# A change to a kernel

A Trainium2 kernel in Tile. Each change is traced through the code before it is run; then its result is given, and at the end why.

## The inputs

From the reference program:

~~~python
D_MODEL = 1024
BATCH = 1
SEQ = 1024
DEPTH = 2
N_EVEN = (DEPTH + 1) // 2
N_ODD = DEPTH // 2
Q_BLOCK = 128
RMS_EPS = 1e-6
NEG_INF = -1e30
FOX_HEADS = 8
FOX_HEAD_DIM = 64
FOX_WIDTH = FOX_HEADS * FOX_HEAD_DIM
FORGET_BIAS_MEAN = 3.0
MLA_HEADS = 8
MLA_NOPE_DIM = 64
MLA_ROPE_DIM = 32
MLA_V_DIM = 64
MLA_Q_RANK = 384
MLA_KV_RANK = 256
ROPE_THETA = 10000.0
EVEN_IN_WIDTH = 3 * FOX_WIDTH + FOX_HEADS + MLA_Q_RANK + MLA_KV_RANK + MLA_ROPE_DIM
EVEN_MIX_WIDTH = FOX_WIDTH + MLA_HEADS * MLA_V_DIM
DIFF_HEADS = 8
DIFF_HEAD_DIM = 64
DIFF_V_DIM = 2 * DIFF_HEAD_DIM
ODD_IN_WIDTH = 4 * DIFF_HEADS * DIFF_HEAD_DIM + DIFF_HEADS * DIFF_V_DIM
ODD_MIX_WIDTH = DIFF_HEADS * DIFF_V_DIM
D_FF = 2816
CONV_WIDTH = 3
kernel_name = 'hybrid_fox_mla_diffattn_convffn_trunk'
_drawn_inputs = setup_inputs
def setup_inputs(seed: int = 0) -> dict:
    key = jax.random.key(seed)
    ks = jax.random.split(key, 23)
    f32 = jnp.float32
    def nrm(k, shape, scale):
        return jax.random.normal(k, shape, f32) * scale
    def gain(k, shape):
        return 1.0 + nrm(k, shape, 0.1)
    return {
        'x': nrm(ks[0], (BATCH, SEQ, D_MODEL), 1.0),
        'norm_mix_pre': gain(ks[1], (DEPTH, D_MODEL)),
        'norm_mix_post': gain(ks[2], (DEPTH, D_MODEL)),
        'norm_ffn_pre': gain(ks[3], (DEPTH, D_MODEL)),
        'norm_ffn_post': gain(ks[4], (DEPTH, D_MODEL)),
        'even_w_in': nrm(ks[5], (N_EVEN, D_MODEL, EVEN_IN_WIDTH), D_MODEL ** -0.5),
        'even_b_forget': FORGET_BIAS_MEAN + nrm(ks[6], (N_EVEN, FOX_HEADS), 0.5),
        'even_q_norm': gain(ks[7], (N_EVEN, MLA_Q_RANK)),
        'even_w_uq': nrm(ks[8], (N_EVEN, MLA_Q_RANK, MLA_HEADS * (MLA_NOPE_DIM + MLA_ROPE_DIM)), MLA_Q_RANK ** -0.5),
        'even_kv_norm': gain(ks[9], (N_EVEN, MLA_KV_RANK)),
        'even_w_ukv': nrm(ks[10], (N_EVEN, MLA_KV_RANK, MLA_HEADS * (MLA_NOPE_DIM + MLA_V_DIM)), MLA_KV_RANK ** -0.5),
        'even_w_out': nrm(ks[11], (N_EVEN, EVEN_MIX_WIDTH, D_MODEL), EVEN_MIX_WIDTH ** -0.5),
        'odd_w_in': nrm(ks[12], (N_ODD, D_MODEL, ODD_IN_WIDTH), D_MODEL ** -0.5),
        'odd_lambda_q1': nrm(ks[13], (N_ODD, DIFF_HEAD_DIM), 0.1),
        'odd_lambda_k1': nrm(ks[14], (N_ODD, DIFF_HEAD_DIM), 0.1),
        'odd_lambda_q2': nrm(ks[15], (N_ODD, DIFF_HEAD_DIM), 0.1),
        'odd_lambda_k2': nrm(ks[16], (N_ODD, DIFF_HEAD_DIM), 0.1),
        'odd_subln': gain(ks[17], (N_ODD, DIFF_V_DIM)),
        'odd_w_out': nrm(ks[18], (N_ODD, ODD_MIX_WIDTH, D_MODEL), ODD_MIX_WIDTH ** -0.5),
        'ffn_w_up': nrm(ks[19], (DEPTH, D_MODEL, 2 * D_FF), D_MODEL ** -0.5),
        'ffn_conv_w': nrm(ks[20], (DEPTH, CONV_WIDTH, D_FF), CONV_WIDTH ** -0.5),
        'ffn_conv_b': nrm(ks[21], (DEPTH, D_FF), 0.02),
        'ffn_w_down': nrm(ks[22], (DEPTH, D_FF, D_MODEL), D_FF ** -0.5),
    }
def setup_inputs(seed=0):
    import zlib
    import numpy as np
    out = dict(_drawn_inputs(seed))
    spreads = {}
    factors = {'odd_lambda_k1': 2.951, 'ffn_conv_b': 3.415, 'odd_lambda_k2': 3.269}
    for name, (base, spread) in spreads.items():
        noise = np.random.default_rng([zlib.crc32(name.encode()), seed]).standard_normal(out[name].shape)
        drawn = base * np.exp(spread * noise) if base else spread * noise
        out[name] = jnp.asarray(drawn.astype(out[name].dtype))
    for name, factor in factors.items():
        out[name] = (out[name] * factor).astype(out[name].dtype)
    return out
~~~

## The kernel

This version passes the check below. Parts that the changes do not touch are left out, as marked.

~~~python
import math
from contextlib import ExitStack
from itertools import chain
import concourse.bass as bass
import concourse.tile as tile
from concourse import mybir
from concourse.masks import make_identity
from concourse._compat import with_exitstack
F32 = mybir.dt.float32
F32R = mybir.dt.float32r
I32 = mybir.dt.int32
BF16 = mybir.dt.bfloat16
AF = mybir.ActivationFunctionType
ALU = mybir.AluOpType
PSUM = bass.MemoryType.PSUM
DRAM = bass.MemoryType.DRAM
P = 128
S = 1024
D = 1024
KT = 8
FF = 2816
NF = 22
NP = 11
TAIL = 5
FOX_DENSE = (21, 21, 16, 16, 21, 21, 5, 13)
DIFF_DENSE = (29, 31, 28, 32, 30, 30, 28, 25)
GRAIN = 1
LAG = 8
NA = 2
PP = 1
WU = 16
VB = ("mm", "mm", "S", "S") * 2
LV = 1
AH = (1, 1)
VT = "Q"
SB = 4
P2T = "mm"
MLA_DENSE = (8, 8, 6, 6, 6, 7, 18, 18)
HALF = 512
EPS = 1e-6
BIG = 3.0e38
LAMBDA_INIT = 0.8 - 0.6 * math.exp(-0.3)
MLA_SCALE = 96.0 ** -0.5
C_CW = 0
C_CB = 132
C_SUB = 176
C_QN = 177
C_KVN = 180
C_BF = 182
NCOL = 183
def R(ap):
    return ap.bitcast(F32R)
@with_exitstack
def trunk(ctx: ExitStack, tc: tile.TileContext, a: dict):
    nc = tc.nc
    sb = ctx.enter_context(tc.tile_pool(name="sb", bufs=1))
    ps = ctx.enter_context(tc.tile_pool(name="ps", bufs=1, space=PSUM))
    dr = ctx.enter_context(tc.tile_pool(name="dr", bufs=1, space=DRAM))
    BUFS = dict(X=14, Q=18, T=6, raw=2, WL=8)
    SHAPE = dict(X=[P, 4, HALF], Q=[P, HALF], T=[P, 1024], raw=[P, 1024], WL=[P, HALF])
    cnt = [0]
    def nm(s):
        cnt[0] += 1
        return f"{s}{cnt[0]}"
    def buf(tag, name):
        return sb.tile(SHAPE[tag], F32, tag=tag, name=nm(name), bufs=BUFS[tag])
    PB = dict(S=2, mm=2, tr=3, pv=1)
    def bank(tag, n=HALF):
        return ps.tile([P, n], F32, tag=tag, name=nm("ps" + tag), bufs=PB[tag])
    def small(n, tag, bufs=SB):
        return sb.tile([P, n], F32, tag=tag, name=nm(tag), bufs=bufs)
    def ostage(name, n=256, bufs=1):
        return sb.tile([P, n], F32, tag="os" + name, name=nm("os" + name), bufs=bufs)
    ident = sb.tile([P, P], F32, tag="ident", name="ident")
    make_identity(nc, ident)
    ones = sb.tile([P, P], F32, tag="ones", name="ones")
    nc.vector.memset(ones, 1.0)
    epsc = sb.tile([P, 1], F32, tag="eps", name="eps")
    nc.vector.memset(epsc, EPS)
    cols = sb.tile([P, NCOL], F32, tag="cols", name="cols")
    maskd = sb.tile([P, P], F32, tag="maskd", name="maskd")
    warm = sb.tile([P, 1], F32, tag="warm", name="warm")
    nc.scalar.activation(warm, epsc, AF.Sqrt)
    clock = bank("pv", 256)
    for _ in range(WU):
        nc.tensor.matmul(clock[:, :P], ones, ones, start=True, stop=True)
    xd = [a["x"]] + [dr.tile([S, D], F32, tag=f"xd{i}", name=f"xd{i}") for i in range(3)] + [a["out"]]
    cn_d = dr.tile([5, P, S], F32, tag="cn_d", name="cn_d")
    kr_d = dr.tile([2, 32, S], F32, tag="kr_d", name="kr_d")
    cr_d = dr.tile([2, S], F32, tag="cr_d", name="cr_d")
    ck_d = dr.tile([8, S], F32, tag="ck_d", name="ck_d")
    oT_d = [dr.tile([2, 8, P, S], F32, tag=f"oT{i}", name=f"oT{i}") for i in range(2)]
    u_d = [{n: dr.tile([NP, P, HALF], F32, tag=f"u{n}{i}", name=f"u{n}{i}") for n in ("A11", "A12", "A22", "S1", "S2", "S3", "S4")}
           for i in range(2)]
    def split(raw, hi, lo, lo_eng=nc.gpsimd):
        nc.scalar.copy(R(hi), raw)
        lo_eng.tensor_tensor(R(lo), raw, hi, ALU.subtract)
    def wload(src, n, tag="WL", cw=HALF, lo_eng=nc.gpsimd):
        raw = buf("raw", "wraw")
        nc.sync.dma_start(raw[:, :n], src)
        res = []
        for c in range(0, n, cw):
            w = min(cw, n - c)
            hi, lo = buf(tag, "whi"), buf(tag, "wlo")
            split(raw[:, c:c + w], hi[:, :w], lo[:, :w], lo_eng)
            res.append((hi, lo))
        return res
    pace = dict(after=None, last=None, spent=0.0)
    behind = mybir.DependencyInfo(mybir.DependencyClass.NoSync, mybir.DependencyReason.DATA)
    def mm3(out, prods, first, last):
        n = len(prods)
        for j, (l, r) in enumerate(prods):
            ins = nc.tensor.matmul(out, R(l), R(r), start=first and j == 0, stop=last and j == n - 1).ins
            pace["spent"] += r.shape[-1] / 2400.0
            pace["last"] = ins
            if pace["after"] is not None:
                tc.add_manual_dep(ins, pace["after"].name, behind, reason="pace")
                pace["after"] = None
    def hl(w, x):
        (wh, wl), (xh, xl) = w, x
        return [(wh, xh), (wh, xl), (wl, xh)]
    def rstd_col(ss, scale, which):
        v, r, s = (small(1, n + which) for n in ("cv", "rr", "cs"))
        nc.scalar.activation(s, ss, AF.Sqrt, bias=epsc, scale=scale)
        nc.vector.tensor_scalar(v, ss, -0.5 * scale, -0.5 * EPS, ALU.mult, ALU.add)
        nc.vector.reciprocal(r, s)
        nc.vector.scalar_tensor_tensor(v, r, r, v, ALU.mult, ALU.mult)
        nc.vector.scalar_tensor_tensor(r, v, 1.5, r, ALU.add, ALU.mult)
        return r
    def rstd_newton(ss, scale, out, eps=None):
        n = ss.shape[1]
        v = small(8, "rv", 2)[:, :n]
        s = small(8, "rs", 2)[:, :n]
        if eps is None:
            nc.vector.tensor_scalar(v, ss, scale, EPS, ALU.mult, ALU.add)
        else:
            nc.vector.scalar_tensor_tensor(v, ss, scale, eps, ALU.mult, ALU.add)
        nc.vector.tensor_scalar(s.bitcast(I32), v.bitcast(I32), 1, None, ALU.arith_shift_right)
        nc.vector.tensor_scalar(out.bitcast(I32), s.bitcast(I32), -1.0, float(0x5F3759DF), ALU.mult, ALU.add)
        for _ in range(3):
            nc.vector.tensor_tensor(s, out, out, ALU.mult)
            nc.vector.tensor_tensor(s, s, v, ALU.mult)
            nc.vector.tensor_scalar(s, s, -0.5, 1.5, ALU.mult, ALU.add)
            nc.vector.tensor_tensor(out, out, s, ALU.mult)
    def gain_bc(src, t):
        nc.sync.dma_start(t, src.partition_broadcast(P))
        return t
    def xq_pair(tag):
        if tag == "T":
            return buf("T", "xr"), buf("T", "xn")
        xq = buf("X", "xq")
        return tuple(xq[:, 2 * i:2 * i + 2, :].rearrange("p a c -> p (a c)") for i in range(2))
    def x_load(m, xi, xq):
        nc.sync.dma_start(xq[0], xd[xi][m * P:(m + 1) * P, :])
    def post_early(n, src, g_post, junk):
        ss = small(1, "sse", 8)
        nc.scalar.activation(junk, src, AF.Square, accum_out=ss)
        nc.gpsimd.tensor_tensor(src, src, g_post[:, n * HALF:(n + 1) * HALF], ALU.mult)
        return ss
    def post_late(m, n, src, sse, early, g_post, xi, xq, pool, cut=False):
        xr, xn = xq
        cs, ce = (slice(i * HALF, (i + 1) * HALF) for i in (n, 1 - n))
        ss = small(1, "ssl")
        nc.scalar.activation(xn[:, cs], src, AF.Square, accum_out=ss)
        nc.vector.tensor_tensor(ss, ss, sse, ALU.add)
        r = rstd_col(ss, 1.0 / D, "post")
        nc.vector.scalar_tensor_tensor(xn[:, cs], src, r, g_post[:, cs], ALU.mult, ALU.mult)
        (nc.gpsimd if pool else nc.vector).tensor_tensor(xr[:, cs], xr[:, cs], xn[:, cs], ALU.add)
        nc.vector.scalar_tensor_tensor(xr[:, ce], early, r, xr[:, ce], ALU.mult, ALU.add)
        for c in (ce, cs) if cut else (slice(0, D),):
            nc.sync.dma_start(xd[xi + 1][m * P:(m + 1) * P, c], xr[:, c])
    def pre_norm_a(xq, g):
        xr, xn = xq
        ss = small(1, "ss1")
        nc.scalar.activation(xn, xr, AF.Square, accum_out=ss)
        r = rstd_col(ss, 1.0 / D, "pre")
        nc.vector.scalar_tensor_tensor(xn, xr, r, g, ALU.mult, ALU.mult)
    def pre_norm_b(xq, evac):
        xn = xq[1]
        for kg in range(2):
            tp = bank("tr")
            for k in range(4):
                nc.tensor.transpose(tp[:, k * P:(k + 1) * P], xn[:, (kg * 4 + k) * P:(kg * 4 + k + 1) * P], ident)
            evac(kg, tp.rearrange("p (k t) -> p k t", k=4))
    def hT_evac(hT, m):
        half, mo = m // 4, (m % 4) * P
        def go(kg, tv):
            if (half, kg, 0) not in hT:
                for j in range(2):
                    hT[half, kg, j] = buf("X", "hT")
            hi = hT[half, kg, 0][:, :, mo:mo + P]
            lo = hT[half, kg, 1][:, :, mo:mo + P]
            nc.scalar.copy(R(hi), tv)
            nc.vector.tensor_tensor(R(lo), tv, hi, ALU.subtract)
        return go
    def hk(hT, half, k, ts=slice(0, HALF)):
        return tuple(hT[half, k // 4, j][:, k % 4, ts] for j in range(2))
    def projT(w, hT, half, nk=KT, M=P, tag="mm"):
        out = bank(tag)
        for k in range(nk):
            wk = tuple(t[:, (k % 4) * M:(k % 4 + 1) * M] for t in w[k // 4])
            mm3(out[:M], hl(wk, hk(hT, half, k)), k == 0, k == nk - 1)
            if k % GRAIN == GRAIN - 1 and k < nk - 1:
                yield
        return out
    marks, ready = [], set()
    def run(g):
        while True:
            try:
                next(g)
            except StopIteration as e:
                return e.value
    def named(name, g):
        yield from g
        ready.add(name)
    def until(dense, *names):
        while not ready.issuperset(names):
            next(dense)
    def weave(head, dense, budget):
        spent = 0.0
        for part in head:
            marks.append(pace["last"])
            while spent < part * budget:
                t0, last = pace["spent"], pace["last"]
                pace["after"] = marks[-1 - LAG] if len(marks) > LAG else None
                end = next(dense, "end") == "end"
                pace["after"], pace["last"] = None, last
                spent += pace["spent"] - t0
                if end:
                    budget = 0.0
    def qk_pair(res, wq, wk, hT, qscale=0.125, steps=(("q", 1), ("q", 0), ("k", 1), ("k", 0))):
        res += [dict(q={}, x={}, k={}) for _ in range(2)]
        src, scales, w = dict(q=wq, k=wk), dict(q=qscale, k=1.0), {}
        for n, half in steps:
            scale = scales[n]
            if n not in w:
                w[n] = wload(src[n], 1024)
            o = yield from projT(w[n], hT, half)
            ta, tb = buf("Q", "qa"), buf("Q", "qb")
            nc.scalar.activation(R(ta[0:64]), o[0:64], AF.Copy, scale=scale)
            nc.scalar.activation(R(tb[64:128]), o[64:128], AF.Copy, scale=scale)
            nc.vector.scalar_tensor_tensor(R(ta[64:128]), o[0:64], scale, ta[0:64], ALU.mult, ALU.subtract)
            nc.vector.scalar_tensor_tensor(R(tb[0:64]), o[64:128], scale, tb[64:128], ALU.mult, ALU.subtract)
            res[0][n][half], res[1][n][half] = ta, tb
            for r in res if n == "q" else []:
                x = buf("Q", "qx")
                nc.sync.dma_start(x[0:64], r["q"][half][64:128])
                nc.sync.dma_start(x[64:128], r["q"][half][0:64])
                r["x"][half] = x
            yield
    def qk2(r, i, half, w):
        qs = slice((i % 4) * P, (i % 4 + 1) * P)
        k = r["k"][half][:, :w]
        return [(r["q"][i // 4][:, qs], k), (r["x"][i // 4][:, qs], k)]
    def scores(prods, i, t, bias, scale=-1.0, diag=None):
        W = (i + 1) * P
        mn = None
        for half in range(0, i // 4 + 1):
            c0, c1 = half * HALF, min(W, (half + 1) * HALF)
            sp = bank("S")
            mm3(sp[:, :c1 - c0], prods(half, c1 - c0), True, True)
            parts = [(c0, c1, bias)]
            if diag is not None and c1 == W:
                parts = [(c0, i * P, bias)] * (c0 < i * P) + [(i * P, W, diag)]
            for d0, d1, bb in parts:
                m2 = small(1, "mn")
                nc.vector.tensor_tensor_reduce(t[:, d0:d1], sp[:, d0 - c0:d1 - c0], bb[:, d0:d1], scale,
                                               BIG if mn is None else mn, ALU.add, ALU.min, m2)
                mn = m2
        return mn
    def softmax_exp(t, W, mn, l=None):
        l = small(1, "l") if l is None else l
        nc.scalar.activation(t[:, :W], t[:, :W], AF.Exp, bias=mn, scale=-1.0, accum_out=l)
        r = small(1, "linv")
        nc.vector.reciprocal(r, l)
        return r
    PTQ = {i: sb.tile([P, HALF], F32, tag=f"pt{i}", name=f"pt{i}") for i in range(2)}
    ptc = [0]
    def pt_slot():
        ptc[0] = (ptc[0] + 1) % 3
        if ptc[0] == 2:
            return PTQ[0], PTQ[1]
        q = PTQ["t"]
        return q[:, 2 * ptc[0], :], q[:, 2 * ptc[0] + 1, :]
    def p_transpose(pts, i0, kb):
        tp = bank("tr")
        first = {}
        c = 0
        for b in (kb, kb + 1):
            for qi in (0, 1):
                if b <= i0 + qi:
                    nc.tensor.transpose(tp[:, c:c + P], pts[qi][:, b * P:(b + 1) * P], ident)
                    first.setdefault(b, (c, qi))
                    c += P
        ph, pl = pt_slot()
        nc.scalar.copy(R(ph[:, :c]), tp[:, :c])
        nc.vector.tensor_tensor(R(pl[:, :c]), tp[:, :c], ph[:, :c], ALU.subtract)
        out = []
        for b in (kb, kb + 1):
            c0, qi = first[b]
            n = (2 - qi) * P
            out.append((b, ph[:, c0:c0 + n], pl[:, c0:c0 + n], qi * P))
        return out
    def pv64(pts, i0, vcols, up, oT, k, done):
        ov = bank("pv", 256)
        nb = i0 + 2
        for kb in range(0, nb, 2):
            for (b, hi, lo, c0) in p_transpose(pts, i0, kb):
                mm3(ov[:, c0:256], [(vcols(b), hi), (vcols(b), lo)], b == 0, b == nb - 1)
                done += (256 - c0) / 9216
            if kb + 2 < nb:
                yield done
        a0, b0 = (64, 0) if up else (0, 64)
        o = ostage("o", bufs=2)
        h, l = ostage("h"), ostage("l")
        ra, rb = slice(a0, a0 + 64), slice(b0, b0 + 64)
        nc.scalar.copy(o[ra], ov[rb])
# ... lines 318 to 320 left out
        qs = slice(i0 * P, i0 * P + 256)
        nc.sync.dma_start(oT[0, k, ra, qs], h[ra])
        nc.sync.dma_start(oT[1, k, ra, qs], l[ra])
        yield done
        return done
    ones_r = R(ones)
    def wo_load(w_src, k0, n, put):
        res = []
        for k in range(0, 4, 2):
            raw = buf("raw", "woraw")
            nc.sync.dma_start(raw.rearrange("p (k c) -> p k c", k=2),
                              w_src[k0 + k:k0 + k + 2, :, n * HALF:(n + 1) * HALF].rearrange("k p c -> p k c"))
            for i in range(2):
                hi, lo = put(k + i)
                split(raw[:, i * HALF:(i + 1) * HALF], hi, lo, nc.gpsimd if i else nc.vector)
                res.append((hi, lo))
        return res
    def oT_load(oT, kg, m):
        ts = []
        for j in range(2):
            t = buf("WL", "ot")
            nc.sync.dma_start(t.rearrange("p (k c) -> p k c", k=4),
                              oT[j, 4 * kg:4 * kg + 4, :, m * P:(m + 1) * P].rearrange("k p c -> p k c"))
            ts.append(t)
        return ts
    def wo_quads(w_src, k0, n):
        q = [buf("X", "wo") for _ in range(2)]
        return wo_load(w_src, k0, n, lambda k: (q[0][:, k, :], q[1][:, k, :]))
    def out_first(w_src, oT, part):
        w = [wo_quads(w_src, 0, n) for n in range(2)]
        for m in range(7, -1, -1):
            ot = oT_load(oT, 0, m)
            for n in range(2):
                if (m // 4, n) not in part:
                    part[m // 4, n] = buf("X", "opart")
                o = bank("mm")
                for k in range(4):
                    mm3(o, hl(tuple(t[:, k * P:(k + 1) * P] for t in ot), w[n][k]), k == 0, k == 3)
                    if k < 3:
                        yield
                nc.scalar.copy(part[m // 4, n][:, m % 4, :], o)
                yield
    def out_second(w_src, oT, part, fin_0, fin_e, fin_a, fin_b, ahead):
        w = [wo_load(w_src, 4, 0, lambda k: (buf("Q", "woh"), buf("Q", "wol"))), wo_quads(w_src, 4, 1)]
        ot = {m: oT_load(oT, 1, m) for m in (7, 6, 5)}
        fin_0(7)
        for m in range(7, -1, -1):
            if m >= 3:
                ot[m - 3] = oT_load(oT, 1, m - 3)
            if m:
                fin_0(m - 1)
            rows = []
            for n in range(2):
                o = bank("S" if n == 0 else "mm")
                r = part[m // 4, n][:, m % 4, :]
                for k in range(4):
                    mm3(o, hl(tuple(t[:, k * P:(k + 1) * P] for t in ot[m]), w[n][k]), k == 0, k == 3)
                nc.vector.tensor_tensor(r, r, o, ALU.add)
                rows.append(r)
                if n == 0:
                    fin_e(m, 0, r)
            fin_a(m, 1, rows[1], rows[0])
            if m == 0:
                ahead(0)
            if m < 7:
                fin_b(m + 1)
        ahead(1)
        fin_b(0)
    def ffn_in_evac(B, m):
        mo = (m % 4) * P
        def part(n, j=None):
            if n not in B:
                B[n] = [buf("X", n) for _ in range(1 if j is None else 2)]
            return B[n][j or 0][:, :, mo:mo + P]
        def tsplit(n, src):
            hi, lo = part(n, 0), part(n, 1)
            nc.scalar.copy(R(hi), src)
            nc.gpsimd.tensor_tensor(R(lo), src, hi, ALU.subtract)
        def psplit(n, tv):
            hi, lo = part(n, 0), part(n, 1)
            nc.scalar.copy(R(hi), tv)
            nc.vector.tensor_tensor(R(lo), tv, hi, ALU.subtract)
        def go(kg, tv):
            if m >= 4:
                b12 = part("T1f")
                if kg == 0:
                    nc.scalar.copy(b12, tv)
                else:
                    t3 = buf("WL", "t3")
                    t3v = t3.rearrange("p (k t) -> p k t", k=4)
                    nc.vector.tensor_tensor(t3v, tv, b12, ALU.subtract)
                    psplit("B22", tv)
                    tsplit("T3", t3v)
            elif kg == 0:
                t1 = part("T1f")
                nc.vector.tensor_tensor(t1, t1, tv, ALU.subtract)
                psplit("B11", tv)
                tsplit("T1", t1)
            else:
                psplit("B21", tv)
        return go
    def ffn_in_sums(B):
        t2 = B["T1f"][0]
        t4 = [buf("T", "t4f") for _ in range(2)]
        fl = lambda q, c: q[:, 2 * c:2 * c + 2, :].rearrange("p a c -> p (a c)")
        B["T2"] = [buf("X", "T2") for _ in range(2)]
        for c, eng in ((0, nc.vector), (1, nc.gpsimd)):
            t = fl(t2, c)
            eng.tensor_tensor(t, fl(B["B22"][0], c), t, ALU.subtract)
            eng.tensor_tensor(t, t, fl(B["B22"][1], c), ALU.add)
            split(t, fl(B["T2"][0], c), fl(B["T2"][1], c), eng)
        for c, eng in ((0, nc.vector), (1, nc.gpsimd)):
            eng.tensor_tensor(t4[c], fl(B["B21"][0], c), fl(t2, c), ALU.subtract)
            eng.tensor_tensor(t4[c], t4[c], fl(B["B21"][1], c), ALU.add)
        B["T4"] = [buf("X", "T4") for _ in range(2)]
        for c, eng in ((0, nc.vector), (1, nc.gpsimd)):
            split(t4[c], fl(B["T4"][0], c), fl(B["T4"][1], c), eng)
        return B
    def ffn_up(layer, H):
        prepped = {}
        def prep(f):
            rg, rv = buf("raw", "wg"), buf("raw", "wv")
            nc.sync.dma_start(rg, a["ffn_up"][layer, f, 0])
            nc.sync.dma_start(rv, a["ffn_up"][layer, f, 1])
            a11, a12, a21, a22 = rg[:, :HALF], rg[:, HALF:], rv[:, :HALF], rv[:, HALF:]
            s1, s2, s3, s4 = (buf("WL", "s") for _ in range(4))
            A = {}
            def sp(n, src, eng):
                hi, lo = buf("Q", n + "h"), buf("Q", n + "l")
                split(src, hi, lo, eng)
                A[n] = (hi, lo)
# ... lines 452 to 463 left out
        def prod(tag, A, B):
            o = bank(tag)
            for k in range(4):
                mm3(o, hl(tuple(t[:, k * P:(k + 1) * P] for t in A), tuple(t[:, k, :] for t in B)), k == 0, k == 3)
            return o
        def col(tap, f):
            c = C_CW + (layer * 3 + tap) * NF + f
            return cols[:, c:c + 1]
        def run_a(f):
            A = prepped[f]
            return prod("S", A["S4"], H["B22"]), prod("tr", A["S3"], H["T3"])
        def run_b(f, p3, p7):
            A = prepped.pop(f)
# ... lines 477 to 498 left out
        def spill(g, y1, y2):
            a11, a21, a12, a22 = y1[:, :HALF], y1[:, HALF:], y2[:, :HALF], y2[:, HALF:]
            t1, t2, t3, t4 = (buf("WL", "us") for _ in range(4))
            nc.gpsimd.tensor_tensor(t1, a21, a22, ALU.add)
            nc.gpsimd.tensor_tensor(t2, t1, a11, ALU.subtract)
            nc.gpsimd.tensor_tensor(t3, a11, a21, ALU.subtract)
            nc.gpsimd.tensor_tensor(t4, a12, t2, ALU.subtract)
            for n, t in (("A11", a11), ("A12", a12), ("A22", a22), ("S1", t1), ("S2", t2), ("S3", t3), ("S4", t4)):
                nc.sync.dma_start(u_d[layer][n][g], t)
# ... lines 508 to 533 left out
        for i, f in enumerate(order):
# ... lines 535 to 540 left out
            if i + 2 < NF:
                prep(order[i + 2])
    def ffn_down(layer, fin_e, fin_a, fin_b):
        wd = a["ffn_down"][layer]
        t3q = [buf("X", "dT") for _ in range(3)]
        t3 = lambda g: t3q[g // 4][:, g % 4, :]
        def bload(k, j, g, n):
            raw = buf("T", "wdraw")
            nc.sync.dma_start(raw[:, :n * HALF].rearrange("p (g c) -> p g c", g=n),
                              wd[k * NP + g:k * NP + g + n, :, j * HALF:(j + 1) * HALF].rearrange("g p c -> p g c"))
            return [raw[:, i * HALF:(i + 1) * HALF] for i in range(n)]
        def comb(dst, x, y, op):
            for d, xx, yy in zip(dst, x, y):
                nc.vector.tensor_tensor(d, xx, yy, op)
            return dst
# ... lines 556 to 572 left out
            def mul(mt, g, t):
                ah, al, bh, bl = t
                ms = slice(mt * P, (mt + 1) * P)
                mm3(banks[mt], hl((ah[:, ms], al[:, ms]), (bh, bl)), g == 0, g == NP - 1)
# ... lines 577 to 635 left out
    def xq_load(m):
        xq = xq_pair("X")
        nc.sync.dma_start(xq[0], xd[0][m * P:(m + 1) * P, :])
        return xq
# ... lines 640 to 655 left out
    def v_evac(V, m, o):
        half = m // 4
        for g in range(2):
            if (g, half) not in V:
                V[g, half] = buf("X", "V")
            vv = V[g, half][:, m % 4, :].rearrange("p (h c) -> p h c", h=4)
            ov = o[:, g * 256:(g + 1) * 256].rearrange("p (h c) -> p h c", h=4)
            nc.scalar.copy(R(vv[:, :, 0:64]), ov)
            nc.vector.tensor_tensor(R(vv[:, :, 64:128]), ov, vv[:, :, 0:64], ALU.subtract)
# ... lines 665 to 677 left out
    for half in range(2):
# ... lines 679 to 707 left out
        sc = bank("mm", 8)
# ... lines 709 to 728 left out
    def vblk(V, h):
        return lambda b: V[h // 4, b // 4][:, b % 4, (h % 4) * P:(h % 4 + 1) * P]
    def fox_head(h, r):
        nk = biasq[:, h % 2, :]
        nc.sync.dma_start(nk, ck_d[h].partition_broadcast(P))
        done = 0.0
        for j in (3, 2, 1, 0):
            pts = []
            for i in (2 * j, 2 * j + 1):
                W = (i + 1) * P
# ... lines 739 to 749 left out
    def projC(w, half, k0, nk, tag="mm"):
        out = bank(tag)
        for k in range(nk):
            mm3(out, hl(tuple(t[:, k * P:(k + 1) * P] for t in w), tuple(M["c"](k0 + k, half, j) for j in range(2))), k == 0, k == nk - 1)
        return out
# ... lines 755 to 759 left out
        rs = {}
# ... lines 761 to 778 left out
        for half in range(2):
# ... lines 780 to 789 left out
    def mla_v(g):
        wvm = wload(a["ukv_v"][g], 512)
        if True:
            for half in range(2):
                V = buf("X", "Vm")
                vm[g, half] = V
                for mp in range(2):
                    o = bank("mm")
                    for mi in range(2):
                        ms = slice((2 * mp + mi) * P, (2 * mp + mi + 1) * P)
                        for k in range(2):
                            mm3(o[:, mi * 256:(mi + 1) * 256],
                                hl(tuple(M["c"](3 + k, half, j)[:, ms] for j in range(2)),
                                   tuple(t[:, k * 256:(k + 1) * 256] for t in wvm[0])), k == 0, k == 1)
                    for mi in range(2):
# ... lines 805 to 809 left out
    def mla_qk(p):
        res = mqk[p]
        for n, src, k0, nk in (("q", a["uq"][p], 0, 3), ("k", a["ukv_k"][p], 3, 2)):
            w = wload(src, nk * P)[0]
            for half in (1, 0):
                cs = slice(half * HALF, (half + 1) * HALF)
                o = projC(w, half, k0, nk)
                for b, (rs, r0) in enumerate(((slice(0, 64), 64), (slice(64, 128), 32))):
                    t = [buf("Q", "mq") for _ in range(2)]
                    nc.scalar.copy(R(t[0][rs]), o[rs])
                    nc.vector.tensor_tensor(R(t[1][rs]), o[rs], t[0][rs], ALU.subtract)
                    h = 2 * p + b
                    for j in range(2):
                        if b:
                            nc.gpsimd.memset(t[j][0:32], 0.0)
                        if n == "q":
                            for y in range(2):
                                nc.sync.dma_start(t[j][r0 + 16 * y:r0 + 16 * y + 16], M["yr"][y][16 * h:16 * h + 16, 2 * half + j, :])
                        else:
                            nc.sync.dma_start(t[j][r0:r0 + 32], kr_d[j, :, cs])
                    res[b][n][half] = t
# ... lines 831 to 842 left out
    def mla_head(h, r):
        K = 96 if h % 2 == 0 else 128
        done = 0.0
        for j in (3, 2, 1, 0):
            pts = []
            for i in (2 * j, 2 * j + 1):
                W = (i + 1) * P
                t = buf("T", "t")
                qs = slice((i % 4) * P, (i % 4 + 1) * P)
                mn = scores(lambda half, w: hl(tuple(x[:K, qs] for x in r["q"][i // 4]), tuple(x[:K, :w] for x in r["k"][half])),
                            i, t, tmask[:, (7 - i) * P:], -MLA_SCALE)
                li = softmax_exp(t, W, mn)
                nc.gpsimd.tensor_scalar(t[:, :W], t[:, :W], li, 1.0, ALU.mult, ALU.mult)
                pts.append(t)
                done += W / 9216
                yield done
            done = yield from pv64(pts, 2 * j, vblk(vm, h), h % 2, oT_d[0], 4 + h // 2, done)
    part = {}
    dense = chain(named("v1", mla_v(1)), *(named(f"m{p}", mla_qk(p)) for p in range(1, 4)),
                  out_first(a["e_out"], oT_d[0], part))
    ready.add("m0")
    for h in range(8):
        until(dense, f"m{h // 2}", *(["v1"] if h == 4 else []))
        weave(mla_head(h, mqk[h // 2][h % 2]), dense, MLA_DENSE[h])
    def mixer_end(layer, w_src, oT, part):
        B, xqs, sse = {}, {}, {}
        gq = buf("X", "gains").rearrange("p (j a) c -> p j (a c)", j=2)
        gpost = gain_bc(a["g_mix_post"][layer], gq[:, 0, :])
        gpre = gain_bc(a["g_ffn_pre"][layer], gq[:, 1, :])
        def fin_0(m):
            xqs[m] = xq_pair("T")
            x_load(m, 2 * layer, xqs[m])
        def fin_e(m, n, src):
            sse[m] = post_early(n, src, gpost, xqs[m][1][:, :HALF])
        def fin_a(m, n, late, early):
            post_late(m, n, late, sse[m], early, gpost, 2 * layer, xqs[m], PP)
            pre_norm_a(xqs[m], gpre)
        def fin_b(m):
            pre_norm_b(xqs.pop(m), ffn_in_evac(B, m))
        up = ffn_up(layer, B)
        out_second(w_src, oT, part, fin_0, fin_e, fin_a, fin_b, lambda n: next(up))
        ffn_in_sums(B)
        run(up)
    def ffn_end(layer, last):
        hT = {}
        gq = buf("X", "gains").rearrange("p (j a) c -> p j (a c)", j=2)
        gpost = gain_bc(a["g_ffn_post"][layer], gq[:, 0, :])
        gpre = None if last else gain_bc(a["g_mix_pre"][layer + 1], gq[:, 1, :])
        xqs, sse = {}, {}
        def fin_e(m, n, src):
            sse[m] = post_early(n, src, gpost, ostage("o", bufs=2).bitcast(BF16))
        def fin_a(m, n, late, early):
            xqs[m] = xq_pair("X")
            x_load(m, 2 * layer + 1, xqs[m])
            post_late(m, n, late, sse[m], early, gpost, 2 * layer + 1, xqs[m], last, last)
            if not last:
                pre_norm_a(xqs[m], gpre)
        def fin_b(m):
            if not last:
                pre_norm_b(xqs.pop(m), hT_evac(hT, m))
        ffn_down(layer, fin_e, fin_a, fin_b)
        return hT
    run(dense)
    mixer_end(0, a["e_out"], oT_d[0], part)
    hT = ffn_end(0, False)
    lv = buf("T", "lv")
    nc.sync.dma_start(lv[:, 0:256], a["lamv"].partition_broadcast(P))
    ls = sb.tile([P, 4], F32, tag="ls", name="ls")
    for j in range(2):
        nc.vector.tensor_tensor(lv[:, 256 + 64 * j:320 + 64 * j], lv[:, 128 * j:128 * j + 64], lv[:, 128 * j + 64:128 * j + 128], ALU.mult)
        nc.vector.tensor_reduce(ls[:, j:j + 1], lv[:, 256 + 64 * j:320 + 64 * j], mybir.AxisListType.X, ALU.add)
    nc.scalar.activation(ls[:, 0:2], ls[:, 0:2], AF.Exp)
    nc.vector.tensor_tensor(ls[:, 2:3], ls[:, 1:2], ls[:, 0:1], ALU.subtract)
    nc.vector.tensor_scalar(ls[:, 2:3], ls[:, 2:3], -LAMBDA_INIT, None, ALU.add)
    nlam = ls[:, 2:3]
    nc.vector.tensor_scalar(ls[:, 3:4], cols[:, C_SUB:C_SUB + 1], 1.0 - LAMBDA_INIT, None, ALU.mult)
    subg = ls[:, 3:4]
    def diff_v(gr, tag="WL"):
        wv = []
        for kp in range(2):
            wv += wload(a["oin_v"][gr, kp], 1024, tag)
        V = dv[gr]
        for half in (0, 1):
            v = V[half] = buf("X", "vd")
            for mp in range(2):
                o = bank("mm")
                for mi in range(2):
                    ms = slice((2 * mp + mi) * P, (2 * mp + mi + 1) * P)
                    for k in range(KT):
                        wk = tuple(t[:, (k % 2) * 256:(k % 2 + 1) * 256] for t in wv[k // 2])
                        mm3(o[:, mi * 256:(mi + 1) * 256], hl(hk(hT, half, k, ms), wk), k == 0, k == KT - 1)
                        if k % (2 * GRAIN) == 2 * GRAIN - 1 and (mi == 0 or k < KT - 1):
                            yield
                ov = o.rearrange("p (m c) -> p m c", m=2)
                hi, lo = v[:, 2 * mp:2 * mp + 2, 0:256], v[:, 2 * mp:2 * mp + 2, 256:512]
                nc.scalar.copy(R(hi), ov)
                nc.vector.tensor_tensor(R(lo), ov, hi, ALU.subtract)
                if mp:
                    ready.add((gr, half))
                yield
    dv = [{} for _ in range(4)]
    dqk = [[] for _ in range(8)]
    diff_qk = lambda h: qk_pair(dqk[h], a["oin_T"][h], a["oin_T"][8 + h], hT, 0.125 * 2.0 ** (h + 1),
                               *([] if h else [(("q", 0), ("k", 0), ("q", 1), ("k", 1))]))
    def sub_a(h, half, o, l):
        sc = bank(SUBB, 4)
        for c in range(2):
            sq = ostage("hl"[c])
            nc.scalar.activation(sq, o[:, c * 256:(c + 1) * 256], AF.Square)
            for m in range(2):
                nc.tensor.matmul(sc[:, 2 * c + m:2 * c + m + 1], sq[:, m * P:(m + 1) * P], ones[:, 0:1], start=True, stop=True)
        r, rhl = small(8, "r8", 2)[:, :4], small(8, "rhl", 2)
        rh, rl = rhl[:, 0:4], rhl[:, 4:8]
        nc.vector.scalar_tensor_tensor(l, l, EPS, l, ALU.mult, ALU.mult)
        rstd_newton(sc, 1.0 / P, r, l)
        nc.vector.tensor_copy(R(rh), r)
        nc.vector.tensor_tensor(rl, r, rh, ALU.subtract)
        return lambda: sub_b(h, half, o, rh, rl)
    def sub_b(h, half, o, rh, rl):
        eng = nc.vector if h == 7 and LV else nc.gpsimd
        for c in range(2):
            dh, dl = ostage("h"), ostage("l")
            for m in range(2):
                ms, mc = slice(m * P, (m + 1) * P), slice(2 * c + m, 2 * c + m + 1)
                eng.tensor_scalar(R(dh[:, ms]), ident, rh[:, mc], 1.0, ALU.mult, ALU.mult)
                eng.tensor_scalar(R(dl[:, ms]), ident, rl[:, mc], 1.0, ALU.mult, ALU.mult)
            rb = bank(SUBB, 256)
            nc.tensor.matmul(rb, ones_r, R(dh), start=True, stop=False)
            nc.tensor.matmul(rb, ones_r, R(dl), start=False, stop=True)
            oc = o[:, c * 256:(c + 1) * 256]
            nc.vector.scalar_tensor_tensor(oc, oc, subg, rb, ALU.mult, ALU.mult)
            oh, ol = ostage("o", bufs=2), ostage("o", bufs=2)
            split(oc, oh, ol, eng)
            qs = slice(half * HALF + c * 256, half * HALF + (c + 1) * 256)
            nc.sync.dma_start(oT_d[1][0, h, :, qs], oh)
            nc.sync.dma_start(oT_d[1][1, h, :, qs], ol)
    def diff_head(h, maps, V, pend):
        hc = (h % 2) * P
        done, ls = 0.0, {}
        for j in (3, 2, 1, 0):
            i0 = 2 * j
            pts = []
            if j % 2:
                l1 = small(4, "l1")
            for i in (i0, i0 + 1):
                W = (i + 1) * P
                lc = l1[:, i % 4:i % 4 + 1]
                es = []
                for r in maps:
                    t = buf("T", "t")
                    mn = scores(lambda half, w: qk2(r, i, half, w), i, t, dist[:, (7 - i) * P:], -(2.0 ** -(h + 1)))
                    rs = softmax_exp(t, W, mn, None if es else lc)
                    es.append(t)
                    done += W / 18432
                    if len(es) < 2:
                        yield done
                f = small(1, "f")
                nc.vector.scalar_tensor_tensor(f, lc, nlam, rs, ALU.mult, ALU.mult)
                nc.vector.scalar_tensor_tensor(es[0][:, :W], es[1][:, :W], f, es[0][:, :W], ALU.mult, ALU.add)
                pts.append(es[0])
                yield done
            if pend:
                pend.append(pend.pop(0)())
                if pend[-1] is None:
                    pend.pop()
            ov = bank("pv", 256)
            nb = i0 + 2
            for kb in range(0, nb, 2):
                for (b, hi, lo, c0) in p_transpose(pts, i0, kb):
                    v = V[b // 4][:, b % 4, :]
                    mm3(ov[:, c0:256], hl((v[:, hc:hc + P], v[:, 256 + hc:256 + hc + P]), (hi, lo)), b == 0, b == nb - 1)
                    done += (256 - c0) / 9216
                if kb + 2 < nb:
                    yield done
            o = osub[:, j // 2, :]
            nc.scalar.copy(o[:, (j % 2) * 256:(j % 2 + 1) * 256], ov)
            if j % 2 == 0:
                pend.append(lambda h=h, j=j, o=o, l1=l1: sub_a(h, j // 2, o, l1))
            yield done
    values, maps = diff_v(0, VT), diff_qk(0)
    while (0, 0) not in ready:
        next(values)
    while not dqk[0] or 0 not in dqk[0][0]["k"]:
        next(maps)
    run(values)
    run(maps)
    PTQ["t"] = buf("X", "ptq")
    misc = buf("X", "distq")
    dist = misc[:, 0:2, :].rearrange("p a c -> p (a c)")
    osub = misc[:, 2:4, :]
    nc.sync.dma_start(dist, a["dist"])
    pend = []
    SUBB = "tr"
    part = {}
    dense = chain(*(named(f"d{n}", diff_qk(n)) if n < 8 else named(f"v{n - 8}", diff_v(n - 8)) for n in (1, 9, 2, 3, 10, 4, 5, 11, 6, 7)),
                  out_first(a["o_out"], oT_d[1], part))
    ready.update(("d0", "v0"))
    for h in range(8):
        until(dense, f"d{h}", f"v{h // 2}")
        weave(diff_head(h, dqk[h], dv[h // 2], pend), dense, DIFF_DENSE[h])
    pend.pop()()()
    run(dense)
    mixer_end(1, a["o_out"], oT_d[1], part)
    ffn_end(1, True)
def _layout(inp):
    import numpy as np
    f = np.float32
    c = np.ascontiguousarray
    def tiles(w, n, width=128):
        k = w.shape[0] // 128
        return c(w.reshape(k, 128, n, width).transpose(2, 1, 0, 3))
    def rows(w, per):
        k = w.shape[0] // 128
        return c(w.reshape(k // per, per, 128, w.shape[1]).transpose(0, 2, 1, 3))
    o = {}
    o["x"] = c(inp["x"].reshape(S, D))
    for name, src in (("g_mix_pre", "norm_mix_pre"), ("g_mix_post", "norm_mix_post"),
                      ("g_ffn_pre", "norm_ffn_pre"), ("g_ffn_post", "norm_ffn_post")):
        o[name] = c(inp[src])
    w = inp["even_w_in"][0]
    o["ein_T"] = tiles(np.concatenate([w[:, :1024], w[:, 1544:2184]], 1), 13).reshape(13, 128, 1024)
    kr = w[:, 2184:2216]
    misc = np.concatenate([kr, kr[:, 16:], kr[:, :16], w[:, 1536:1544]], 1)
    o["ein_misc"] = c(misc.reshape(8, 128, 72).transpose(1, 0, 2)).reshape(128, 576)
    o["ein_v"] = rows(w[:, 1024:1536], 2).reshape(4, 128, 1024)
    uq = inp["even_w_uq"][0].reshape(384, 8, 96)
    uq = np.concatenate([uq[:, :, :64].reshape(384, 512), uq[:, :, 64:80].reshape(384, 128), uq[:, :, 80:].reshape(384, 128)], 1)
    o["uq"] = tiles(uq, 6).reshape(6, 128, 384)
    ukv = inp["even_w_ukv"][0].reshape(256, 8, 128)
    o["ukv_k"] = tiles(c(ukv[:, :, :64]).reshape(256, 512), 4).reshape(4, 128, 256)
    o["ukv_v"] = tiles(c(ukv[:, :, 64:]).reshape(256, 512), 2, 256).reshape(2, 128, 512)
    o["e_out"] = c(inp["even_w_out"][0]).reshape(8, 128, 1024)
    o["o_out"] = c(inp["odd_w_out"][0]).reshape(8, 128, 1024)
    w = inp["odd_w_in"][0]
    o["oin_T"] = tiles(w[:, :2048], 16).reshape(16, 128, 1024)
    v = w[:, 2048:].reshape(2, 4, 128, 4, 256)
    o["oin_v"] = c(v.transpose(3, 0, 2, 1, 4)).reshape(4, 2, 128, 1024)
    up = inp["ffn_w_up"].reshape(2, 8, 128, 2, NF, 128)
    o["ffn_up"] = c(up.transpose(0, 4, 3, 2, 1, 5)).reshape(2, NF, 2, 128, 1024)
    o["ffn_down"] = c(inp["ffn_w_down"].reshape(2, NF, 128, 1024))
    cols = np.zeros((128, NCOL), f)
    cols[:, C_CW:C_CW + 132] = inp["ffn_conv_w"].reshape(2, 3, NF, 128).transpose(3, 0, 1, 2).reshape(128, 132)
    cols[:, C_CB:C_CB + 44] = inp["ffn_conv_b"].reshape(2, NF, 128).transpose(2, 0, 1).reshape(128, 44)
    cols[:, C_SUB] = inp["odd_subln"][0]
    cols[:, C_QN:C_QN + 3] = inp["even_q_norm"][0].reshape(3, 128).T
    cols[:, C_KVN:C_KVN + 2] = inp["even_kv_norm"][0].reshape(2, 128).T
    cols[:8, C_BF] = inp["even_b_forget"][0]
    o["cols"] = cols
    o["lamv"] = c(np.concatenate([inp["odd_lambda_q1"][0], inp["odd_lambda_k1"][0], inp["odd_lambda_q2"][0], inp["odd_lambda_k2"][0]]))
    inv = (f(10000.0) ** (-np.arange(0, 32, 2, dtype=f) / f(32))).astype(f)
    ang = (np.arange(S, dtype=f)[:, None] * inv[None, :]).astype(f)
    cos, sin = np.cos(ang).astype(f).T, np.sin(ang).astype(f).T
    o["rope_q"] = c(np.stack([np.tile(cos, (8, 1)), np.tile(sin, (8, 1))]))
    o["rope_k"] = c(np.concatenate([cos, cos, -sin, sin]))
    p_, j_ = np.arange(128)[:, None], np.arange(1024)[None, :]
    dist = (p_ + 896 - j_).astype(f)
    o["tmask"] = np.where(dist >= 0, f(0), f(-1e30)).astype(f)
    o["maskd"] = c(o["tmask"][:, 896:])
    o["dist"] = np.where(dist >= 0, -dist, f(-1e30)).astype(f)
    return o
def kernel(**inputs):
# ... lines 1104 to 1111 left out
    for name, arr in lay.items():
        arrays[f"in_{name}_dram"] = arr
        args[name] = nc.dram_tensor(f"in_{name}_dram", arr.shape, _mybir.dt.from_np(arr.dtype), kind="ExternalInput").ap()
    args["out"] = nc.dram_tensor("out_0_dram", (S, D), _mybir.dt.float32, kind="ExternalOutput").ap()
    with _tile.TileContext(nc, schedule_with_timeline_sim=True, auto_bufs=True) as tc:
        trunk(tc, args)
    r = _run(nc, [arrays], core_ids=[0])
    return r.results[0]["out_0_dram"].reshape(1, S, D)
~~~

## The check

Each version is built for the chip and then run in the instruction-level simulator with its race detector on. The run must end, and the outputs must be finite and agree with the reference within bounds. A version can fail by a data race, a semaphore race, a deadlock, NaN or inf, wrong values, a read of memory that it has not written, or a refusal by the build. The simulator fills memory that was never written with NaN and refuses most reads of bytes that still belong to an earlier tile. Tile gives a tile its slot at its first write; tiles of one tag take their slots in the order in which the code first writes them, while other ready work may be reordered; a deadlock over slots is found when the kernel is built. The race detector takes semaphore waits and drains, with what follows from them, as order. Queue order serves between TensorE's matmuls and transposes, except in the row-tile case below; on another engine it does not order a compute instruction's write after an earlier compute instruction's read, whatever the distance. It also counts as data races, when nothing orders them, two engines on one PSUM bank and 32-partition quadrant, reads included; two matmuls from different row tiles of one tiling mode into one bank and quadrant; and two Pool instructions in which different Q7 cores both read or both write the same 16 partitions, the cores being counted from each operand's start partition. A wait on an engine's compute instruction covers its earlier compute instructions. Most reads of SBUF or PSUM bytes last written under another tensor's name are refused, padding included.

## Change 1, to the kernel above

~~~diff
--- before.py
+++ after.py
@@ -139,9 +139,8 @@
         nc.vector.tensor_scalar(out.bitcast(I32), s.bitcast(I32), -1.0, float(0x5F3759DF), ALU.mult, ALU.add)
         for _ in range(3):
             nc.vector.tensor_tensor(s, out, out, ALU.mult)
-            nc.vector.tensor_tensor(s, s, v, ALU.mult)
-            nc.vector.tensor_scalar(s, s, -0.5, 1.5, ALU.mult, ALU.add)
-            nc.vector.tensor_tensor(out, out, s, ALU.mult)
+            nc.vector.scalar_tensor_tensor(s, s, -0.5, v, ALU.mult, ALU.mult)
+            nc.vector.scalar_tensor_tensor(out, s, 1.5, out, ALU.add, ALU.mult)
     def gain_bc(src, t):
         nc.sync.dma_start(t, src.partition_broadcast(P))
         return t
@@ -269,8 +268,11 @@
                 mn = m2
         return mn
     def softmax_exp(t, W, mn, l=None):
-        l = small(1, "l") if l is None else l
+        inv = l is None
+        l = small(1, "l") if inv else l
         nc.scalar.activation(t[:, :W], t[:, :W], AF.Exp, bias=mn, scale=-1.0, accum_out=l)
+        if not inv:
+            return None
         r = small(1, "linv")
         nc.vector.reciprocal(r, l)
         return r
@@ -360,12 +362,12 @@
                         yield
                 nc.scalar.copy(part[m // 4, n][:, m % 4, :], o)
                 yield
-    def out_second(w_src, oT, part, fin_0, fin_e, fin_a, fin_b, ahead):
+    def out_second(w_src, oT, part, fin_0, fin_e, fin_a, fin_b, ahead, rest):
         w = [wo_load(w_src, 4, 0, lambda k: (buf("Q", "woh"), buf("Q", "wol"))), wo_quads(w_src, 4, 1)]
         ot = {m: oT_load(oT, 1, m) for m in (7, 6, 5)}
         fin_0(7)
         for m in range(7, -1, -1):
-            if m >= 3:
+            if m >= 3 and m < 7:
                 ot[m - 3] = oT_load(oT, 1, m - 3)
             if m:
                 fin_0(m - 1)
@@ -380,6 +382,10 @@
                 if n == 0:
                     fin_e(m, 0, r)
             fin_a(m, 1, rows[1], rows[0])
+            if m == 7:
+                if rest:
+                    rest()
+                ot[4] = oT_load(oT, 1, 4)
             if m == 0:
                 ahead(0)
             if m < 7:
@@ -864,7 +870,7 @@
     for h in range(8):
         until(dense, f"m{h // 2}", *(["v1"] if h == 4 else []))
         weave(mla_head(h, mqk[h // 2][h % 2]), dense, MLA_DENSE[h])
-    def mixer_end(layer, w_src, oT, part):
+    def mixer_end(layer, w_src, oT, part, rest=None):
         B, xqs, sse = {}, {}, {}
         gq = buf("X", "gains").rearrange("p (j a) c -> p j (a c)", j=2)
         gpost = gain_bc(a["g_mix_post"][layer], gq[:, 0, :])
@@ -880,7 +886,7 @@
         def fin_b(m):
             pre_norm_b(xqs.pop(m), ffn_in_evac(B, m))
         up = ffn_up(layer, B)
-        out_second(w_src, oT, part, fin_0, fin_e, fin_a, fin_b, lambda n: next(up))
+        out_second(w_src, oT, part, fin_0, fin_e, fin_a, fin_b, lambda n: next(up), rest)
         ffn_in_sums(B)
         run(up)
     def ffn_end(layer, last):
@@ -944,20 +950,25 @@
     dqk = [[] for _ in range(8)]
     diff_qk = lambda h: qk_pair(dqk[h], a["oin_T"][h], a["oin_T"][8 + h], hT, 0.125 * 2.0 ** (h + 1),
                                *([] if h else [(("q", 0), ("k", 0), ("q", 1), ("k", 1))]))
-    def sub_a(h, half, o, l):
-        sc = bank(SUBB, 4)
-        for c in range(2):
-            sq = ostage("hl"[c])
-            nc.scalar.activation(sq, o[:, c * 256:(c + 1) * 256], AF.Square)
-            for m in range(2):
-                nc.tensor.matmul(sc[:, 2 * c + m:2 * c + m + 1], sq[:, m * P:(m + 1) * P], ones[:, 0:1], start=True, stop=True)
-        r, rhl = small(8, "r8", 2)[:, :4], small(8, "rhl", 2)
-        rh, rl = rhl[:, 0:4], rhl[:, 4:8]
+    def sub_a(h, halves, l):
+        n = len(halves)
+        sc = bank(SUBB, 4 * n)
+        for i, half in enumerate(halves):
+            for c in range(2):
+                sq = ostage("hl"[c])
+                nc.scalar.activation(sq, osub[:, half, c * 256:(c + 1) * 256], AF.Square)
+                for m in range(2):
+                    b = 4 * i + 2 * c + m
+                    nc.tensor.matmul(sc[:, b:b + 1], sq[:, m * P:(m + 1) * P], ones[:, 0:1], start=True, stop=True)
+        r, rhl = small(8, "r8", 2)[:, :4 * n], small(16, "rhl", 2)
+        rh, rl = rhl[:, :4 * n], rhl[:, 8:8 + 4 * n]
+        l = l[:, 4 * halves[0]:4 * halves[0] + 4 * n]
         nc.vector.scalar_tensor_tensor(l, l, EPS, l, ALU.mult, ALU.mult)
         rstd_newton(sc, 1.0 / P, r, l)
         nc.vector.tensor_copy(R(rh), r)
         nc.vector.tensor_tensor(rl, r, rh, ALU.subtract)
-        return lambda: sub_b(h, half, o, rh, rl)
+        return [lambda i=i, half=half: sub_b(h, half, osub[:, half, :], rh[:, 4 * i:4 * i + 4], rl[:, 4 * i:4 * i + 4])
+                for i, half in enumerate(halves)]
     def sub_b(h, half, o, rh, rl):
         eng = nc.vector if h == 7 and LV else nc.gpsimd
         for c in range(2):
@@ -978,15 +989,13 @@
             nc.sync.dma_start(oT_d[1][1, h, :, qs], ol)
     def diff_head(h, maps, V, pend):
         hc = (h % 2) * P
-        done, ls = 0.0, {}
+        done, l1s = 0.0, small(8, "l1", 2)
         for j in (3, 2, 1, 0):
             i0 = 2 * j
             pts = []
-            if j % 2:
-                l1 = small(4, "l1")
             for i in (i0, i0 + 1):
                 W = (i + 1) * P
-                lc = l1[:, i % 4:i % 4 + 1]
+                lc = l1s[:, i:i + 1]
                 es = []
                 for r in maps:
                     t = buf("T", "t")
@@ -997,17 +1006,17 @@
                     if len(es) < 2:
                         yield done
                 f = small(1, "f")
-                nc.vector.scalar_tensor_tensor(f, lc, nlam, rs, ALU.mult, ALU.mult)
+                nc.vector.tensor_scalar(f, rs, lc, nlam, ALU.mult, ALU.mult)
                 nc.vector.scalar_tensor_tensor(es[0][:, :W], es[1][:, :W], f, es[0][:, :W], ALU.mult, ALU.add)
                 pts.append(es[0])
                 yield done
             if pend:
-                pend.append(pend.pop(0)())
-                if pend[-1] is None:
-                    pend.pop()
+                pend[:0] = pend.pop(0)() or []
             ov = bank("pv", 256)
             nb = i0 + 2
             for kb in range(0, nb, 2):
+                if j == 3 and kb == 4 and pend:
+                    pend.pop(0)()
                 for (b, hi, lo, c0) in p_transpose(pts, i0, kb):
                     v = V[b // 4][:, b % 4, :]
                     mm3(ov[:, c0:256], hl((v[:, hc:hc + P], v[:, 256 + hc:256 + hc + P]), (hi, lo)), b == 0, b == nb - 1)
@@ -1016,8 +1025,10 @@
                     yield done
             o = osub[:, j // 2, :]
             nc.scalar.copy(o[:, (j % 2) * 256:(j % 2 + 1) * 256], ov)
-            if j % 2 == 0:
-                pend.append(lambda h=h, j=j, o=o, l1=l1: sub_a(h, j // 2, o, l1))
+            if h == 7 and j % 2 == 0:
+                pend.append(lambda half=j // 2: sub_a(h, [half], l1s))
+            elif j == 0:
+                pend.append(lambda: sub_a(h, [0, 1], l1s))
             yield done
     values, maps = diff_v(0, VT), diff_qk(0)
     while (0, 0) not in ready:
@@ -1040,9 +1051,12 @@
     for h in range(8):
         until(dense, f"d{h}", f"v{h // 2}")
         weave(diff_head(h, dqk[h], dv[h // 2], pend), dense, DIFF_DENSE[h])
-    pend.pop()()()
+    pend.pop(0)()
+    def rest():
+        while pend:
+            pend[:0] = pend.pop(0)() or []
     run(dense)
-    mixer_end(1, a["o_out"], oT_d[1], part)
+    mixer_end(1, a["o_out"], oT_d[1], part, rest)
     ffn_end(1, True)
 def _layout(inp):
     import numpy as np
~~~

### Trace

1. The hunks in diff order:
   - `rstd_newton`: the last three operations of each Newton trip become two `scalar_tensor_tensor` operations on `s`, `v`, `out`.
   - `softmax_exp`: returns None when `l` is passed, so it skips tag `linv`.
   - `out_second`: takes `rest`. The load of `ot[4]` (two `WL` slots) moves behind `fin_a(7, ...)`.
   - `mixer_end`: forwards `rest`.
   - `sub_a`: takes a list of halves, 4 or 8 columns of a `tr` bank, `r8` at 8 wide and `rhl` at 16 wide. It returns a list of closures.
   - `diff_head`: one `l1` tile of 8 columns per head, `f` by `tensor_scalar`, a new way of draining `pend`, an extra pop at `j == 3 and kb == 4`, and new appends.
   - Tail: `pend.pop(0)()` and a `rest` that drains `pend`.

2. Newton. Before: s = out², s = s·v, s = -0.5·s + 1.5, out = out·s. After: s = (out²·-0.5)·v, then out = (s + 1.5)·out. The algebra is the same. All operands are SBUF slices of width `n`, and the in-place output has the same pattern as its input. This closes on `nc.vector.scalar_tensor_tensor(out, s, 1.5, out, ALU.add, ALU.mult)`.

3. Does anyone use the missing return? In `diff_head` the call is `softmax_exp(t, W, mn, None if es else lc)`. The first map has `es == []`, so `lc` is passed and `rs` is None. The second map has one entry in `es`, so `l` is None and `rs` is the reciprocal. `f` is formed after both maps and takes the second `rs`. `mla_head` passes no `l`. The call in `fox_head` is in left-out lines and cannot be checked.
   - `nc.vector.tensor_scalar(f, rs, lc, nlam, ALU.mult, ALU.mult)` has two [P, 1] pointer scalars, both fp32. The Trainium skill's VectorE page asks only that two such scalars share a dtype. The product rs·lc·nlam is unchanged.

4. Columns of `l1s`. Block i writes `l1s[:, i:i + 1]` for i = 6, 7, 4, 5, 2, 3, 0, 1, so all 8 are written by the end of j=0. `sub_a` for `[0, 1]` uses `l[:, 0:8]`. Its `b = 4 * i + 2 * c + m` gives half 0 columns 0..3 and half 1 columns 4..7, which are the token blocks. For head 7 with `[1]` the slice is `l[:, 4:8]`, complete after j=2; with `[0]` it is `l[:, 0:4]`, complete after j=0. The in-place square touches disjoint columns. In `rhl`, `rh` is 0:8 and `rl` is 8:16, both written before `sub_b` reads them. `sc` is 8 fp32 columns of one bank, every matmul there is a group of one, and nothing accumulates across a clear. Two `l1` slots cover head h and head h+1, and the reader of head h's tile is issued in head h+1 at j=3. These indices agree.

5. `WL` slots at `out_second`. `ot[7]`, `ot[6]`, `ot[5]` take six of eight. At m=7 the guard `m < 7` skips the early load, the matmuls read `ot[7]`, and `ot[4]` takes the last two. At m=6 `ot[3]` needs the slots of `ot[7]`, whose readers are already issued. First-write order among these tiles is still 7, 6, 5, 4, 3. No cycle appears, and the guard loads each m exactly once.

6. `pend` through an ordinary head. Head 0 starts with an empty list and at j=0 appends A0 = `sub_a(0, [0, 1])`. Head 1, j=3: `pend[:0] = pend.pop(0)() or []` evaluates the right side first, so A0 runs and the list becomes [b0, b1], b0 for half 0 and b1 for half 1. Here `nb` is 8 and kb runs 0, 2, 4, 6. At kb=4 `pend.pop(0)()` runs b0, leaving [b1]. Question: does half 1 of head 0 survive until b1 runs?
   - The end of j=3 does `o = osub[:, j // 2, :]`, that is `osub[:, 1, :]`, then `nc.scalar.copy(o[:, 256:512], ov)` with head 1's data.
   - b1 runs only at j=2. It reads `osub[:, 1, 256:512]`, which is no longer head 0's output. Tile orders these accesses in program order, so this is no race; the contents are simply replaced.
   - b1 then scales those bytes in place through `scalar_tensor_tensor(oc, oc, subg, rb, ...)`. Head 0's rows 768..1023 in `oT_d[1]` hold head 1's output with head 0's rstd, and head 1's own block is corrupted before its squares are taken.
   - The same happens at every handover, 0→1 through 6→7. That alone gives finite wrong values.

7. `pend` through head 7. On entry it is [A6].
   - j=3: A6 gives [b6_0, b6_1]; at kb=4 b6_0 runs, leaving [b6_1].
   - j=2: b6_1 runs and returns None, so the list is empty. Then `if h == 7 and j % 2 == 0` appends A7_1.
   - j=1: A7_1 runs and the list is [b7_1]. The extra pop needs j == 3 and does not fire.
   - j=0: b7_1 runs, the list is empty, and A7_0 is appended.
   - Exit: [A7_0].

8. Tail. `pend.pop(0)()` calls A7_0, that is `sub_a(7, [0], l1s)`. It computes `rh` and `rl` and returns a one-element list holding b7_0. The statement drops the return value; nothing puts it back in `pend`. `rest` then meets `while pend:` with an empty list and does nothing. The replaced line `pend.pop()()()` called the returned closure as well.

9. Who else writes those bytes? Head 7, half 0 of `oT_d[1]` is written only by `nc.sync.dma_start(oT_d[1][0, h, :, qs], oh)` and its twin for `ol` in `sub_b`, with `qs` inside 0..511. `pv64` takes its target as a parameter, and the visible `mla_head` call passes `oT_d[0]`. The fox call is not printed, but layer 0's output is read from `oT_d[0]`. So `oT_d[1][:, 7, :, 0:512]` has no writer.

10. Who reads them? `oT_load(oT, 1, m)` takes heads 4..7 at columns m·128. For m = 7, 6, 5, 4 the columns are 512..1023, written by b7_1. For m=3, issued at the trip m=6, the source includes head 7, columns 384..511, never written. m = 2, 1, 0 follow the same way. The loaded tile feeds `mm3` for k=3 with start column 384 of `ot`, so what a completed load brings would pass into `o`, into `r`, and onward through the norms. The reads of `out_first` cover heads 0..3 only and are unaffected.

11. Remaining places. The extra `sub_b` at kb=4 takes `tr` banks between transposes. Each `tr` tile in `p_transpose` is evacuated before the next is asked for, so three slots suffice. Its operands are legal: Pool touches only SBUF (`ident`, `rh`, `rl`, `dh`, `dl`, `oc`, `oh`, `ol`), and `rb` in PSUM is read by VectorE. `mixer_end(0, ...)` has `rest=None`, guarded by `if rest:`.

12. Weighing. Two faults are certain on every schedule. The overwrite of half 1 (step 6) would show only in the final comparison. The dropped closure (steps 7 to 10) makes the second output projection read DRAM bytes that nothing wrote, and is met during the run, before any comparison. That read is expected to be reported first, as a read of unwritten memory; the same bytes could instead be reported as NaN. The build is expected to go through, and the forecast is a failure at the load of `ot[3]`.

Verdict before the run: it reads memory that it has not written, or goes out of bounds (chance of passing: 2 in 100).

### Result

The version produced NaN or inf.

~~~text
NonfiniteError: oT1_101 has 16384 nan elements, 25%
~~~

## Trying a fix

Steps 8 to 10: `oT1_101` points to `oT_d[1]`; 16384 = 128·128 elements, head 7's block of the 65536 loaded for m=3, hence 25%. The tail must keep the closure. Step 6's overwrite needs half 1 scaled first, so the closure list is reversed.

~~~diff
--- before.py
+++ after.py
@@ -969,5 +969,5 @@
         nc.vector.tensor_tensor(rl, r, rh, ALU.subtract)
         return [lambda i=i, half=half: sub_b(h, half, osub[:, half, :], rh[:, 4 * i:4 * i + 4], rl[:, 4 * i:4 * i + 4])
-                for i, half in enumerate(halves)]
+                for i, half in reversed(list(enumerate(halves)))]
     def sub_b(h, half, o, rh, rl):
         eng = nc.vector if h == 7 and LV else nc.gpsimd
@@ -1052,5 +1052,5 @@
         until(dense, f"d{h}", f"v{h // 2}")
         weave(diff_head(h, dqk[h], dv[h // 2], pend), dense, DIFF_DENSE[h])
-    pend.pop(0)()
+    pend[:0] = pend.pop(0)() or []
     def rest():
         while pend:
~~~

`rest` now stores head 7's half 0 before `ot[3]` is loaded. At each handover half 1 is scaled at `kb == 4`, before the j=3 copy, and half 0 at j=2, before the j=1 copy. The new risk is that `distq` holds its `X` slot until `rest`; beside four `opart`, `gains` and two `wo` that makes eight of 14, and the `B` tiles start later. Left-out lines remain a small risk, so a pass is likely. Chance of passing: 90 in 100.

The patched version passed the check.

The pass confirms both hunks together; neither was run alone, so the reversal's need rests on the code, and the patched version was not run on a chip. The patch cures both faults and gives up no part of the change: only the two halves' turns are exchanged. Popping both closures before the copy that ends j=3 would also save half 1.

## Why change 1 failed

The case turns on a rule of the check: bytes that no instruction has written hold NaN fill. Before the change, `pend.pop()()()` protected the block by calling the returned closure too.

The second fault breaks another rule: Tile keeps conflicting accesses in program order but does not keep contents, so a deferred read of `osub` must be issued before the next head's copy into that half. Before the change, `sub_a` and `sub_b` of half 1 were both called before the next head began.

A chip would be harmed too, by the code alone: leftover DRAM contents would enter the second output projection. That is not run.

The trace in hindsight. Steps 7 to 10 reached the real cause, but the predicted kind of report was not the one given. Step 12 is false in "expected to be reported first, as a read of unwritten memory": the report was NaN, which the step had named only as the alternative. The result settles the doubt over a writer in the left-out lines (step 9): head 7's block was NaN.

Step 6 named a second fault, half 1 in `osub` overwritten before its `sub_b`. No run shows it alone. The patched version lacks it, through `reversed(list(enumerate(halves)))`. Step 3 left `fox_head` open.

To carry over. When deferred work is a chain of closures, follow the queue to empty at the last head and check that every returned closure is kept and called. Check also that each one runs before the next head overwrites the buffer it reads.
